# A change to a kernel

A Trainium2 kernel in Tile. Each change is traced through the code before it is run; then its result is given, and at the end why.

## The inputs

From the reference program:

~~~python
D_MODEL = 1024
BATCH = 1
SEQ = 1024
DEPTH = 1
N_META = 16
BLOCK = 128
WINDOW = 128
HEAD_DIM = 64
A_HEADS = D_MODEL // 256
A_V_DIM = 2 * HEAD_DIM
A_WIDTH = A_HEADS * A_V_DIM
B_HEADS = D_MODEL // 128
B_KV_HEADS = max(1, B_HEADS // 4)
B_GROUP = B_HEADS // B_KV_HEADS
B_WIDTH = B_HEADS * HEAD_DIM
D_FF = -(-8 * D_MODEL // (3 * 256)) * 256
EPS = 1e-6
QA_W = A_HEADS * 2 * HEAD_DIM
KA_W = A_HEADS * 2 * HEAD_DIM
VA_W = A_WIDTH
QB_W = B_WIDTH
KB_W = B_KV_HEADS * HEAD_DIM
VB_W = B_KV_HEADS * HEAD_DIM
GATE_W = D_MODEL
PROJ_W = QA_W + KA_W + VA_W + QB_W + KB_W + VB_W + 2 * GATE_W
kernel_name = "hybrid_diffattn_swa_gated_encoder"
_drawn_inputs = setup_inputs
def setup_inputs(seed: int = 0) -> dict:
    key = jax.random.key(seed)
    ks = jax.random.split(key, 20)
    def w(k, shape, fan_in):
        return jax.random.normal(k, shape, jnp.float32) * (fan_in ** -0.5)
    def gain(k, shape):
        return 1.0 + 0.02 * jax.random.normal(k, shape, jnp.float32)
    return {
        "x": jax.random.normal(ks[0], (BATCH, SEQ, D_MODEL), jnp.float32),
        "meta_tokens": jax.random.normal(ks[1], (N_META, D_MODEL), jnp.float32),
        "norm_mix": gain(ks[2], (DEPTH, D_MODEL)),
        "w_in": w(ks[3], (DEPTH, D_MODEL, PROJ_W), D_MODEL),
        "lambda_q1": 0.1 * jax.random.normal(ks[4], (DEPTH, HEAD_DIM), jnp.float32),
        "lambda_k1": 0.1 * jax.random.normal(ks[5], (DEPTH, HEAD_DIM), jnp.float32),
        "lambda_q2": 0.1 * jax.random.normal(ks[6], (DEPTH, HEAD_DIM), jnp.float32),
        "lambda_k2": 0.1 * jax.random.normal(ks[7], (DEPTH, HEAD_DIM), jnp.float32),
        "subln_gain": gain(ks[8], (DEPTH, A_V_DIM)),
        "sink_logits": 0.5 * jax.random.normal(ks[9], (DEPTH, B_HEADS), jnp.float32),
        "w_branch_a": w(ks[10], (DEPTH, A_WIDTH, D_MODEL), A_WIDTH),
        "w_branch_b": w(ks[11], (DEPTH, B_WIDTH, D_MODEL), B_WIDTH),
        "w_out": w(ks[12], (DEPTH, D_MODEL, D_MODEL), D_MODEL),
        "norm_ffn": gain(ks[13], (DEPTH, D_MODEL)),
        "w_ff_gate": w(ks[14], (DEPTH, D_MODEL, D_FF), D_MODEL),
        "w_ff_up": w(ks[15], (DEPTH, D_MODEL, D_FF), D_MODEL),
        "w_ff_down": w(ks[16], (DEPTH, D_FF, D_MODEL), D_FF),
        "norm_final": gain(ks[17], (D_MODEL,)),
    }
def setup_inputs(seed=0):
    import zlib
    import numpy as np
    out = dict(_drawn_inputs(seed))
    spreads = {}
    factors = {'norm_mix': 3.231,
     'lambda_k1': 3.904,
     'lambda_q2': 4.143,
     'subln_gain': 6.242,
     'sink_logits': 64.0,
     'norm_ffn': 3.974,
     'norm_final': 8.264}
    for name, (base, spread) in spreads.items():
        noise = np.random.default_rng([zlib.crc32(name.encode()), seed]).standard_normal(out[name].shape)
        drawn = base * np.exp(spread * noise) if base else spread * noise
        out[name] = __import__('jax').numpy.asarray(drawn.astype(out[name].dtype))
    for name, factor in factors.items():
        out[name] = (out[name] * factor).astype(out[name].dtype)
    return out
~~~

## The kernel

This version passes the check below.

~~~python
from contextlib import ExitStack
from itertools import chain
import concourse.bass as bass
import concourse.tile as tile
from concourse import mybir
from concourse.masks import make_identity
from concourse._compat import with_exitstack
F32 = mybir.dt.float32
F32R = mybir.dt.float32r
I32 = mybir.dt.int32
AF = mybir.ActivationFunctionType
ALU = mybir.AluOpType
AX = mybir.AxisListType
PSUM = bass.MemoryType.PSUM
DRAM = bass.MemoryType.DRAM
P = 128
S = 1024
D = 1024
NM = 16
L = S + NM
DC = D // P
NT = S // P
HD = 64
AH = 4
BH = 8
BG = 2
FF = 2816
NF = FF // P
EPS = 1e-6
LAMBDA_INIT = 0.2
FAR = 1e32
SC = 5
N_WAIT = 2
PP2 = 2
COMBINE_POOL = (0, 1, 2, 3)
SLOTS = "sgssngssgstgntgnt"
S_BUFS = (2, 2)
AT_BUFS = 2
G_BUFS = 2
HOLD = 36
GT_BUFS = 4
WB_BUFS = 3
RAW_BUFS = 2
G_HEAD = 4
G_FIRST = 18
QK_BUFS = 3
W_BUFS = 2
X_BUFS = 2
T_LAG = 1
LAG = 2
E_STEPS = 2
GROUP = 2
SCHED = dict(schedule_with_timeline_sim=True)
C_QA, C_KA, C_VA, C_QB, C_KB, C_VB, C_GA, C_GB = 0, 512, 1024, 1536, 2048, 2176, 2304, 3328
@with_exitstack
def encoder_block(ctx: ExitStack, tc: tile.TileContext, x, meta, norm_mix, w_in, lq1, lk1, lq2, lk2,
                  subln, sink, w_ba, w_bb, w_o, norm_ffn, w_g, w_u, w_d, norm_final, out, dbg=None):
    nc = tc.nc
    x = x[0]
    out = out[0]
    w_in, w_ba, w_bb, w_o = w_in[0], w_ba[0], w_bb[0], w_o[0]
    w_g, w_u, w_d = w_g[0], w_u[0], w_d[0]
    def f32(ap):
        return ap.bitcast(F32)
    def pool(name, side="left", space=None, bufs=1):
        kw = {} if space is None else {"space": space}
        if space is not DRAM:
            kw["reuse_waits"] = "tile"
        cm = tc.tile_pool(name=name, bufs=bufs, side=side, **kw)
        p = cm.__enter__()
        return p, lambda: cm.__exit__(None, None, None)
    const, close_const = pool("const")
    small, close_small = pool("small", bufs=4)
    dram, close_dram = pool("dram", space=DRAM)
    def bank(p, tag, name, bufs):
        return p.tile([P, 512], F32, tag=tag, name=name, bufs=bufs)
    qa_d = [dram.tile([2, P, S], F32, name=f"qa_d{h}") for h in range(AH)]
    ka_d = [dram.tile([2, P, L], F32, name=f"ka_d{h}") for h in range(AH)]
    va_d = [dram.tile([P, 2, 9, P], F32, name=f"va_d{h}") for h in range(AH)]
    g_d = [dram.tile([P, S], F32, name=f"g_d{i}") for i in range(16)]
    ya_d = [dram.tile([P, S], F32, name=f"ya_d{h}") for h in range(4)]
    yb_d = [dram.tile([P, S], F32, name=f"yb_d{h}") for h in range(4)]
    ident = const.tile([P, P], F32, name="ident")
    make_identity(nc, ident)
    ones = const.tile([P, 1], F32, name="ones")
    nc.gpsimd.memset(ones, 1.0)
    neg_half = const.tile([P, 4], F32, name="neg_half")
    nc.gpsimd.memset(neg_half, -0.5)
    def split(hi, lo, src, lo_eng):
        nc.scalar.activation(hi, src, AF.Copy)
        lo_eng.tensor_tensor(lo, src, f32(hi), ALU.subtract)
    def rstd_of(ss, n, parts, name):
        r = small.tile([P, 1], F32, tag="rstd", name=name)
        nc.gpsimd.tensor_scalar(r[:parts], ss, 1.0 / n, EPS, ALU.mult, ALU.add)
        nc.gpsimd.tensor_tensor(r[:parts], r[:parts], neg_half[:parts, 0:1], ALU.pow)
        return r
    def row(p, src, n, name):
        t = p.tile([P, n], F32, name=name, bufs=1)
        nc.sync.dma_start(t, src.broadcast_to([P, n]))
        return t
    def normed(p, src, parts, gain, name, tag="xn", bufs=2, on_pool=False):
        xn = p.tile([P, D], F32, tag=tag, name=f"xn_{name}", bufs=bufs)
        ss = small.tile([P, 1], F32, tag="ss", name=f"ss_{name}")
        nc.scalar.activation(xn[:parts], src, AF.Square, accum_out=ss[:parts])
        r = rstd_of(ss[:parts], D, parts, f"rstd_{name}")
        if on_pool:
            nc.gpsimd.tensor_scalar(xn[:parts], src, r[:parts], 1.0, ALU.mult, ALU.mult)
            nc.gpsimd.tensor_tensor(xn[:parts], xn[:parts], gain[:parts], ALU.mult)
        else:
            nc.vector.scalar_tensor_tensor(xn[:parts], src, r[:parts], gain[:parts], ALU.mult, ALU.mult)
        return xn
    def transposed(pp, xn, parts, hi, lo, at, name):
        for b in range(2):
            pt = pp(f"ptn_{name}_{b}").rearrange("p (c t) -> p c t", c=4)
            for c in range(4):
                k = 4 * b + c
                nc.tensor.transpose(pt[:, c, :parts], xn[:parts, k * P:(k + 1) * P], ident[:parts, :parts])
            h = hi[:, 4 * b:4 * b + 4, at:at + parts]
            nc.scalar.activation(h, pt[:, :, :parts], AF.Copy)
            nc.vector.tensor_tensor(lo[:, 4 * b:4 * b + 4, at:at + parts], pt[:, :, :parts], f32(h), ALU.subtract)
    acon, close_acon = pool("acon", "right")
    hpool, close_hpool = pool("hpool", "right")
    wpool, close_wpool = pool("wpool", "right")
    stage, close_stage = pool("stage", "right")
    psum2 = None
    psum1, close_psum1 = pool("psum1", space=PSUM)
    def pp_bank(name):
        return bank(psum1, "pp", name, 3 if psum1 is not psum2 else PP2)
    hT_hi = hpool.tile([P, DC, L], F32R, name="hT_hi")
    hT_lo = hpool.tile([P, DC, L], F32R, name="hT_lo")
    Q_CHUNKS = [(0, 512), (512, 512)]
    A_CHUNKS = [(0, 352), (352, 352), (704, 336)]
    KB_CHUNKS = [(0, 256), (256, 256), (512, 256), (768, 272)]
    QB_CHUNKS = [(0, 256), (256, 256), (512, 256), (768, 256)]
    K_CHUNKS = [(0, 384), (384, 384), (768, 272)]
    queue = []
    def prep(col, name, p=None):
        w = wpool.tile([P, DC, P], F32, tag="w", name=f"w_{name}", bufs=2)
        nc.sync.dma_start(w, w_in[:, col:col + P].rearrange("(c p) n -> p c n", p=P))
        p, bufs = (p, 1) if p else (wpool, W_BUFS)
        wh = p.tile([P, DC, P], F32R, tag="wh", name=f"wh_{name}", bufs=bufs)
        wl = p.tile([P, DC, P], F32R, tag="wl", name=f"wl_{name}", bufs=bufs)
        split(wh, wl, w, nc.gpsimd)
        return wh, wl
    order = [C_KB, C_QB, C_VB]
    for h in range(AH):
        order += [C_QA + h * P, C_KA + h * P, C_VA + h * P]
        if h == 1:
            order += [C_QB + 2 * P, C_QB + 3 * P]
    order += [C_GB + i * P for i in range(8)] + [C_GA + i * P for i in range(8)]
    prepped = {}
    def ensure(n):
        while order and len(prepped) < n:
            col = order.pop(0)
            prepped[col] = prep(col, f"c{col}")
    def project_steps(col, chunks, name, evac):
        wh, wl = prepped.pop(col)
        terms = [(wh, hT_hi), (wh, hT_lo), (wl, hT_hi)]
        for at, n in chunks:
            ps = pp_bank(f"pp_{name}_{at}")
            for c in range(DC):
                for i, (a, b) in enumerate(terms):
                    nc.tensor.matmul(ps[:, :n], a[:, c, :], b[:, c, at:at + n],
                                     start=(c == 0 and i == 0), stop=(c == DC - 1 and i == 2))
                if c == DC - 1:
                    evac(ps[:, :n], at, n)
                yield
    def project(col, chunks, name, evac):
        ensure(1)
        for _ in project_steps(col, chunks, name, evac):
            pass
        ensure(W_BUFS - 1)
    def evac_split(scale, consume):
        def run(ps, at, n):
            st = stage.tile([P, 2, 512], F32R, tag="qk", name="qk_stage", bufs=QK_BUFS)
            hi, lo = st[:, 0, :n], st[:, 1, :n]
            if scale is None:
                nc.scalar.activation(hi, ps, AF.Copy)
                nc.vector.tensor_tensor(lo, ps, f32(hi), ALU.subtract)
            else:
                nc.scalar.activation(hi, ps, AF.Copy, scale=scale)
                nc.vector.scalar_tensor_tensor(lo, ps, scale, f32(hi), ALU.mult, ALU.subtract)
            consume(f32(st), at, n)
        return run
    def project_v(col, name, evac):
        vt = bpool.tile([P, L + NM], F32, tag="vt", name=f"vt_{name}", bufs=1)
        project(col, K_CHUNKS, name, lambda ps, at, n: nc.scalar.copy(vt[:, at:at + n], ps))
        nc.vector.tensor_copy(vt[:, L:L + NM], vt[:, S:L])
        for b in range(3):
            nb = 4 if b < 2 else 1
            kp = P if b < 2 else 2 * NM
            pt = pp_bank(f"pv_{name}_{b}").rearrange("p (c t) -> p c t", c=4)
            for i in range(nb):
                k = 4 * b + i
                nc.tensor.transpose(pt[:kp, i, :], vt[:, k * P:k * P + kp], ident)
            evac(pt[:kp, :nb, :], 4 * b, nb, kp)
    bpool, close_bpool = pool("bpool")
    kb = [bpool.tile([P, 2, NT, 144], F32R, name=f"kb{g}") for g in range(BG)]
    vb = [bpool.tile([P, 9, P], F32R, name=f"vb{g}") for g in range(BG)]
    def kb_consume(st, at, n):
        b0, nb = at // P, n // P
        for g in range(BG):
            rows = slice(64 * g, 64 * g + 64)
            for hl in range(2):
                for var, dst in ((0, slice(64 * hl, 64 * hl + 64)), (1, slice(64 - 64 * hl, 128 - 64 * hl))):
                    nc.sync.dma_start(f32(kb[g])[dst, var, b0:b0 + nb, 0:P],
                                      st[rows, hl, :nb * P].rearrange("p (b k) -> p b k", k=P))
                    if n % P:
                        nc.sync.dma_start(f32(kb[g])[dst, var, :, P:144],
                                          st[rows, hl, nb * P:n].unsqueeze(1).broadcast_to([64, NT, NM]))
    def vb_evac(pt, k0, nb, kp):
        for g in range(BG):
            src = pt[:, :, 64 * g:64 * g + 64]
            hi = vb[g][:kp, k0:k0 + nb, 0:64]
            lo = vb[g][:kp, k0:k0 + nb, 64:128]
            nc.scalar.activation(hi, src, AF.Copy)
            nc.vector.tensor_tensor(lo, src, f32(hi), ALU.subtract)
    def new_qb(g):
        return bpool.tile([P, 4, S], F32R, tag="qb", name=f"qb{g}", bufs=1)
    def qb_steps(g, qb, jj):
        j = 2 * g + jj
        def consume(st, at, n):
            for par in range(2):
                for hl in range(2):
                    nc.sync.dma_start(f32(qb)[64 * hl:64 * hl + 64, 2 * jj + par, at:at + n],
                                      st[64 * par:64 * par + 64, hl, :n])
        return project_steps(C_QB + j * P, QB_CHUNKS if j < 2 else Q_CHUNKS, f"qb{j}", evac_split(qbs[:, j:j + 1], consume))
    def project_qb(g, qb):
        for jj in range(2):
            ensure(1)
            for _ in qb_steps(g, qb, jj):
                pass
            ensure(W_BUFS - 1)
    def attend_b(g, t, qb):
        nm = f"{g}_{t}"
        b0, b1 = max(t - 1, 0), min(t + 2, NT)
        nb = b1 - b0
        W = nb * 144
        j0 = b0 - t + 1
        tb = tbx[:, j0:j0 + nb, :].rearrange("p j k -> p (j k)")
        st = bpool.tile([P, 4, 432], F32, tag="bs", name=f"bs_{nm}", bufs=2)
        mn = small.tile([P, 4], F32, tag="bmn", name=f"bmn_{nm}")
        dn = small.tile([P, 4], F32, tag="bdn", name=f"bdn_{nm}")
        es = small.tile([P, 4], F32, tag="bes", name=f"bes_{nm}")
        hs = slice(4 * g, 4 * g + 4)
        for r in range(4):
            ps = bank(psum1, "bs", f"bps_{nm}_{r}", 2)
            for v in range(2):
                nc.tensor.matmul(ps[:, :W], qb[:, r, t * P:(t + 1) * P],
                                 kb[g][:, v, b0:b1, :].rearrange("p b k -> p (b k)"), start=(v == 0), stop=(v == 1))
            nc.vector.tensor_tensor_reduce(st[:, r, :W], ps[:, :W], tb, 2.0 ** -(4 * g + r + 1), nsink[:, 4 * g + r:4 * g + r + 1],
                                           ALU.add, ALU.min, mn[:, r:r + 1])
        nc.vector.tensor_tensor(es, mn, sinkb[:, hs], ALU.add)
        for r in range(4):
            nc.scalar.activation(st[:, r, :W], st[:, r, :W], AF.Exp, bias=mn[:, r:r + 1], scale=-1.0,
                                 accum_out=dn[:, r:r + 1])
        nc.scalar.activation(es, es, AF.Exp)
        nc.vector.tensor_tensor(dn, dn, es, ALU.add)
        nc.vector.reciprocal(dn, dn)
        for r in range(4):
            nc.gpsimd.tensor_scalar(st[:, r, :W], st[:, r, :W], dn[:, r:r + 1], 1.0, ALU.mult, ALU.mult)
        md = bpool.tile([P, 4, 2 * NM], F32, tag="bmd", name=f"bmd_{nm}", bufs=2)
        own = (t - b0) * 144 + P
        nc.gpsimd.tensor_copy(md.rearrange("p r (a k) -> p r a k", a=2),
                              st[:, :, own:own + NM].unsqueeze(2).broadcast_to([P, 4, 2, NM]))
        def finish():
            py = bank(psum1, "by", f"bpy_{nm}", 1)
            blocks = [(k, P, (k - b0) * 144) for k in range(b0, b1)] + [(8, 2 * NM, (t - b0) * 144 + P)]
            for k, kp, o in blocks:
                pt = bank(psum1, "bt", f"bpt_{nm}_{k}", 2).rearrange("p (r t) -> p r t", r=4)
                for r in range(4):
                    nc.tensor.transpose(pt[:kp, r, :], st[:, r, o:o + P] if k < 8 else md[:, r], ident)
                tr = bpool.tile([P, 2, 4, P], F32R, tag="btr", name=f"btr_{nm}_{k}", bufs=4)
                nc.scalar.activation(tr[:kp, 0], pt[:kp], AF.Copy)
                lo = tr[:, 1] if k < 8 else tr[:NM, 0]
                nc.vector.tensor_tensor(lo, pt[:lo.shape[0]], f32(tr[:lo.shape[0], 0]), ALU.subtract)
                for hl in range(2 if k < 8 else 1):
                    nc.tensor.matmul(py, vb[g][:kp, k, :], tr[:kp, hl].rearrange("p r t -> p (r t)"),
                                     start=(k == b0 and hl == 0), stop=(k == 8))
            y1 = bpool.tile([64, 512], F32, tag="by1", name=f"by1_{nm}", bufs=2)
            nc.scalar.copy(y1, py[64:128])
            nc.vector.tensor_tensor(y1, py[0:64], y1, ALU.add)
            for jj in range(2):
                for par in range(2):
                    r = 2 * jj + par
                    nc.sync.dma_start(yb_d[2 * g + jj][64 * par:64 * par + 64, t * P:(t + 1) * P],
                                      y1[:, r * P:(r + 1) * P])
        return finish
    qb = new_qb(0)
    qbs = acon.tile([P, 4], F32, name="qbs")
    for j in range(4):
        nc.gpsimd.memset(qbs[0:64, j:j + 1], -(2.0 ** (2 * j - 2)))
        nc.gpsimd.memset(qbs[64:128, j:j + 1], -(2.0 ** (2 * j - 1)))
    gmix = bpool.tile([P, D], F32, tag="bys", name="gmix", bufs=1)
    xts, xns, done, early = {}, {}, [], []
    def load_x(t):
        xts[t] = bpool.tile([P, D], F32, tag="btr", name=f"x_{t}", bufs=4)
        if t < NT:
            nc.sync.dma_start(xts[t], x[t * P:(t + 1) * P, :])
        else:
            nc.sync.dma_start(xts[t][:NM], meta)
    def norm_x(t):
        parts = P if t < NT else NM
        i = len(done)
        done.append(t)
        tag, bufs = ("vt", 1) if i % 3 == 2 else ("bs", 2)
        xns[t] = normed(bpool, xts.pop(t)[:parts], parts, gmix, f"a{t}", tag=tag, bufs=bufs)
    def turn_x(t):
        parts = P if t < NT else NM
        transposed(lambda name: bank(psum1, "bt", name, 2), xns.pop(t), parts, hT_hi, hT_lo, t * P, f"a{t}")
    def advance(n):
        while n > 0 and early:
            g, left = early[0]
            next(g)
            n -= 1
            if left == 1:
                early.pop(0)
            else:
                early[0] = (g, left - 1)
    load_x(0)
    nc.sync.dma_start(gmix, norm_mix.broadcast_to([P, D]))
    load_x(1)
    ensure(1)
    norm_x(0)
    load_x(2)
    norm_x(1)
    turn_x(0)
    ensure(2)
    load_x(3)
    norm_x(2)
    turn_x(1)
    p_kb = project_steps(C_KB, KB_CHUNKS, "kb", evac_split(None, kb_consume))
    p_q0 = qb_steps(0, qb, 0)
    p_q1 = qb_steps(0, qb, 1)
    prepped[C_QB + P] = prep(C_QB + P, "qbx", bpool)
    early += [(p_kb, DC), (p_q0, DC), (p_q1, DC)]
    advance(E_STEPS)
    load_x(NT)
    norm_x(3)
    turn_x(2)
    advance(E_STEPS)
    load_x(4)
    norm_x(4)
    turn_x(3)
    early += [(p_kb, DC), (p_q0, DC), (p_q1, DC)]
    advance(E_STEPS)
    load_x(5)
    norm_x(NT)
    norm_x(5)
    turn_x(4)
    advance(E_STEPS)
    load_x(6)
    norm_x(6)
    turn_x(NT)
    turn_x(5)
    early += [(p_kb, DC), (p_q0, DC), (p_q1, DC)]
    advance(E_STEPS)
    load_x(7)
    norm_x(7)
    turn_x(6)
    advance(E_STEPS)
    turn_x(7)
    early += [(p_kb, DC), (p_q0, DC), (p_q1, DC)]
    advance(100)
    dist = acon.tile([P, 1920], F32, name="dist")
    tbx = acon.tile([P, 3, 144], F32, name="tbx")
    for i in range(2):
        cols = slice(960 * i, 960 * i + 960)
        it = bpool.tile([P, 960], I32, tag="btr", name=f"it{i}", bufs=4)
        nc.gpsimd.iota(it, [[-1, 960]], base=896 - 960 * i, channel_multiplier=1)
        nc.vector.tensor_copy(dist[:, cols], it)
        neg = bpool.tile([P, 960], F32, tag="btr", name=f"neg{i}", bufs=4)
        nc.vector.tensor_scalar(neg, dist[:, cols], -1.0, None, ALU.mult)
        nc.vector.tensor_tensor(dist[:, cols], dist[:, cols], neg, ALU.max)
    far = bpool.tile([P, 384], F32, tag="btr", name="far", bufs=4)
    win = dist[:, 768:1152]
    nc.vector.tensor_scalar(far, win, 128.5, FAR, ALU.is_gt, ALU.mult)
    nc.vector.tensor_tensor(tbx[:, :, 0:P], win.rearrange("p (j k) -> p j k", j=3),
                            far.rearrange("p (j k) -> p j k", j=3), ALU.max)
    for j in range(3):
        nc.gpsimd.memset(tbx[:, j, P:144], 0.0 if j == 1 else FAR)
    no_dist = acon.tile([P, NM], F32, name="no_dist")
    nc.gpsimd.memset(no_dist, 0.0)
    far_a = acon.tile([P, 1], F32, name="far_a")
    nc.gpsimd.memset(far_a, 3e38)
    gsub = acon.tile([P, 1], F32, name="gsub")
    nc.sync.dma_start(gsub, subln.rearrange("o p -> p o"), allow_slow_non_contiguous=True)
    nc.vector.tensor_scalar(gsub, gsub, 1.0 - LAMBDA_INIT, None, ALU.mult)
    sinkb = acon.tile([P, BH], F32, name="sinkb")
    nc.sync.dma_start(sinkb, sink.broadcast_to([P, BH]))
    nsink = acon.tile([P, BH], F32, name="nsink")
    nc.vector.tensor_scalar(nsink, sinkb, -1.0, None, ALU.mult)
    neglam = acon.tile([P, 1], F32, name="neglam")
    lam_in = bpool.tile([P, 4, HD], F32, tag="by1", name="lam_in", bufs=2)
    for i, v in enumerate((lq1, lk1, lq2, lk2)):
        nc.sync.dma_start(lam_in[:, i, :], v.broadcast_to([P, HD]))
    lam_p = bpool.tile([P, 2, HD], F32, tag="bys", name="lam_p", bufs=1)
    nc.vector.tensor_tensor(lam_p, lam_in[:, 0::2, :], lam_in[:, 1::2, :], ALU.mult)
    lam_s = acon.tile([P, 2], F32, name="lam_s")
    nc.vector.tensor_reduce(lam_s, lam_p, AX.X, ALU.add)
    nc.scalar.activation(lam_s, lam_s, AF.Exp)
    nc.vector.tensor_scalar(neglam, lam_s[:, 1:2], lam_s[:, 0:1], LAMBDA_INIT, ALU.subtract, ALU.subtract)
    project_v(C_VB, "vb", vb_evac)
    def project_a(h):
        def q_consume(st, at, n):
            for m in range(2):
                nc.sync.dma_start(qa_d[h][m, :, at:at + n].rearrange("(a d) t -> d a t", a=2),
                                  st[64 * m:64 * m + 64, :, :n])
        def k_consume(st, at, n):
            for m in range(2):
                nc.sync.dma_start(ka_d[h][m, :, at:at + n].rearrange("(a d) t -> d a t", a=2),
                                  st[64 * m:64 * m + 64, :, :n])
        def va_evac(pt, k0, nb, kp):
            vs = stage.tile([P, 2, 4, P], F32R, tag="qk", name="va_stage", bufs=QK_BUFS)
            hi, lo = vs[:kp, 0, :nb, :], vs[:kp, 1, :nb, :]
            nc.scalar.activation(hi, pt, AF.Copy)
            nc.vector.tensor_tensor(lo, pt, f32(hi), ALU.subtract)
            nc.sync.dma_start(va_d[h][:kp, :, k0:k0 + nb, :], f32(vs)[:kp, :, :nb, :])
        project(C_QA + h * P, Q_CHUNKS, f"qa{h}", evac_split(-(2.0 ** (2 * h - 1)), q_consume))
        project(C_KA + h * P, K_CHUNKS, f"ka{h}", evac_split(None, k_consume))
        project_v(C_VA + h * P, f"va{h}", va_evac)
    def units_b(g, qb):
        pending = None
        for t in range(NT):
            nxt = attend_b(g, t, qb)
            if pending:
                pending()
            pending = nxt
        pending()
    units_b(0, qb)
    project_a(0)
    project_a(1)
    qb = new_qb(1)
    project_qb(1, qb)
    units_b(1, qb)
    project_a(2)
    project_a(3)
    close_bpool()
    close_psum1()
    def branch_w(p, o, src, nme):
        w = p.tile([P, 4, P], F32, tag="w", name=f"wbr{nme}_{o}", bufs=2)
        nc.sync.dma_start(w, src[:, o * P:(o + 1) * P].rearrange("(c p) n -> p c n", p=P))
        wh = p.tile([P, 2, 4, P], F32R, tag="wh", name=f"wbh{nme}_{o}", bufs=WB_BUFS)
        split(wh[:, 0], wh[:, 1], w, nc.gpsimd)
        return wh
    def branch_mm(ps, w, src, tk):
        for j in range(4):
            for n, (a, b) in enumerate(((0, 0), (0, 1), (1, 0))):
                nc.tensor.matmul(ps, w[:, a, j, :], src[j][:, b, tk],
                                 start=(j == 0 and n == 0), stop=(j == 3 and n == 2))
    def gate_steps():
        for i in range(16):
            def g_evac(ps, at, n, i=i):
                st = gstage.tile([P, 512], F32, tag="g", name="gate_stage", bufs=G_BUFS)
                nc.scalar.copy(st, ps)
                nc.sync.dma_start(g_d[i][:, at:at + n], st)
            ensure(1)
            col = (C_GB if i < 8 else C_GA) + (i % 8) * P
            for _ in project_steps(col, Q_CHUNKS, f"g{i}", g_evac):
                yield
            ensure(W_BUFS - 1)
    close_stage()
    gstage, close_stage = pool("gstage", "right")
    apool, close_apool = pool("apool")
    psum2, close_psum2 = pool("psum2", space=PSUM)
    psum1 = psum2
    def load_a(h):
        p = apool
        qs, ks = [None, None], [None, None]
        for m in (1, 0):
            q = qs[m] = p.tile([P, S], F32R, tag=f"q{m}", name=f"aq{h}_{m}")
            k = ks[m] = p.tile([P, 2, L], F32R, tag=f"k{m}", name=f"ak{h}_{m}")
            nc.sync.dma_start(f32(q), qa_d[h][m])
            nc.sync.dma_start(f32(k)[:, 0, :], ka_d[h][m])
            for hl in range(2):
                nc.sync.dma_start(f32(k)[64 - 64 * hl:128 - 64 * hl, 1, :], ka_d[h][m, 64 * hl:64 * hl + 64, :])
        v = p.tile([P, 2, 9, P], F32R, tag="v", name=f"av{h}")
        nc.sync.dma_start(f32(v)[:, :, 0:8, :], va_d[h][:, :, 0:8, :])
        nc.sync.dma_start(f32(v)[:2 * NM, 0, 8, :], va_d[h][:2 * NM, 0, 8, :])
        nc.sync.dma_start(f32(v)[2 * NM:3 * NM, 0, 8, :], va_d[h][:NM, 1, 8, :])
        return qs, ks, v
    def scores_a(h, t, ld, s):
        slope = 2.0 ** -(2 * (h + 1))
        qs, ks, _ = ld
        nm = f"{h}_{t}"
        mn = small.tile([P, 2, 4], F32, tag="amn", name=f"amn_{nm}")
        dn = small.tile([P, 2], F32, tag="adn", name=f"adn_{nm}")
        u0 = 896 - t * P
        for m in (1, 0):
            s[m] = apool.tile([P, L + 2 * NM], F32, tag=f"s{m}", name=f"as{m}_{nm}", bufs=S_BUFS[m])
            low = far_a
            for i, (k0, n) in enumerate(A_CHUNKS):
                ps = bank(psum2, "sc", f"aps_{nm}_{m}_{k0}", SC)
                for vv in range(2):
                    nc.tensor.matmul(ps[:, :n], qs[m][:, t * P:(t + 1) * P], ks[m][:, vv, k0:k0 + n],
                                     start=(vv == 0), stop=(vv == 1))
                parts = [(k0, min(k0 + n, S), dist[:, u0 + k0:u0 + min(k0 + n, S)])]
                if k0 + n > S:
                    parts.insert(0, (S, L, no_dist))
                for j, (a, b, far_by) in enumerate(parts):
                    nc.vector.tensor_tensor_reduce(s[m][:, a:b], ps[:, a - k0:b - k0], far_by, slope, low,
                                                   ALU.add, ALU.min, mn[:, m, i + j:i + j + 1])
                    low = mn[:, m, i + j:i + j + 1]
                if i < 2:
                    yield
            nc.scalar.activation(s[m][:, 0:L], s[m][:, 0:L], AF.Exp, bias=low, scale=-1.0, accum_out=dn[:, m:m + 1])
            nc.vector.reciprocal(dn[:, m:m + 1], dn[:, m:m + 1])
            if m:
                (nc.gpsimd if t % 4 in COMBINE_POOL else nc.vector).tensor_scalar(
                    s[1][:, 0:L], s[1][:, 0:L], dn[:, 1:2], neglam, ALU.mult, ALU.mult)
            yield
        nc.vector.scalar_tensor_tensor(s[0][:, 0:L], s[0][:, 0:L], dn[:, 0:1], s[1][:, 0:L], ALU.mult, ALU.add)
        nc.gpsimd.tensor_copy(s[0][:, L:L + 2 * NM].rearrange("p (a k) -> p a k", a=2),
                              s[0][:, S:L].unsqueeze(1).broadcast_to([P, 2, NM]))
    def transpose_a(h, t, s, at_):
        i = t % 2
        for b in range(3):
            nb = 4 if b < 2 else 1
            kp = P if b < 2 else 3 * NM
            pt = bank(psum2, "sc", f"apt_{h}_{t}_{b}", SC).rearrange("p (k t) -> p k t", k=4)
            for j in range(nb):
                k = 4 * b + j
                nc.tensor.transpose(pt[:kp, j, :], s[:, k * P:k * P + kp], ident)
            hi = at_[:kp, 4 * b:4 * b + nb, 0, i * P:(i + 1) * P]
            lo = at_[:, 4 * b:4 * b + nb, 1, i * P:(i + 1) * P] if b < 2 else hi[:NM]
            nc.scalar.activation(hi, pt[:kp, :nb], AF.Copy)
            nc.vector.tensor_tensor(lo, pt[:lo.shape[0], :nb], f32(hi)[:lo.shape[0]], ALU.subtract)
            yield
    def values_a(h, t, v, at_, py):
        cols = slice(t % 4 // 2 * 256, t % 4 // 2 * 256 + 256)
        for part in range(3):
            for k in range(3 * part, 3 * part + 3):
                kp = P if k < 8 else 3 * NM
                for j, (a, b) in enumerate(((0, 0), (0, 1), (1, 0)) if k < 8 else ((0, 0),)):
                    nc.tensor.matmul(py[:, cols], v[:kp, a, k, :], at_[:kp, k, b, :],
                                     start=(k == 0 and j == 0), stop=(k == 8))
            yield
    def normed_a(h, c, py):
        nm = f"{h}_{c}"
        ysq = apool.tile([P, 512], F32, tag="ysq", name=f"ysq_{nm}", bufs=1)
        nc.scalar.activation(ysq, py, AF.Square)
        yg = apool.tile([P, 512], F32, tag="yg", name=f"yg_{nm}", bufs=2)
        nc.scalar.activation(yg, py, AF.Copy, scale=gsub)
        yield
        pst = bank(psum2, "sc", f"apst_{nm}", SC)
        for i in range(4):
            nc.tensor.matmul(pst[:, i:i + 1], ysq[:, i * P:(i + 1) * P], ones, start=True, stop=True)
        f = small.tile([P, 4], F32, tag="af", name=f"af_{nm}", bufs=2)
        nc.vector.tensor_scalar(f, pst[:, 0:4], 1.0 / P, EPS, ALU.mult, ALU.add)
        nc.gpsimd.tensor_tensor(f, f, neg_half, ALU.pow)
        for _ in range(N_WAIT):
            yield
        pf = bank(psum2, "sc", f"apf_{nm}", SC)
        for i in range(4):
            nc.tensor.transpose(pf[:, i * P:(i + 1) * P], f[:, i:i + 1].broadcast_to([P, P]), ident)
        nc.vector.tensor_tensor(yg, yg, pf, ALU.mult)
        nc.sync.dma_start(ya_d[h][:, c * 512:c * 512 + 512], yg)
        yield
    gates = gate_steps()
    n_gates = [256 - HOLD]
    def fill(n):
        while n > 0 and n_gates[0] > 0:
            n, n_gates[0] = n - 1, n_gates[0] - 1
            next(gates, None)
    acc = [None]
    def turn(done):
        h, t, s, at_, v = done
        yield from transpose_a(h, t, s[0], at_)
    def later(done):
        h, t, s, at_, v = done
        if t % 4 == 1:
            acc[0] = bank(psum2, "acc", f"apy_{h}_{t}", 1)
        yield from values_a(h, t, v, at_, acc[0])
        if t % 4 == 3:
            yield from normed_a(h, t // 4, acc[0])
    order_pe = tc.manual_schedule(engines={mybir.EngineType.PE})
    order_pe.__enter__()
    tiles, turning, tail = [], iter(()), []
    def step_tail():
        while tail and next(tail[0], True):
            tail.pop(0)
    for n in range(AH * NT + T_LAG):
        scoring, turning = iter(()), iter(())
        if n < AH * NT:
            h, t = divmod(n, NT)
            if t == 0:
                ld = load_a(h)
                fill(G_HEAD if h else G_FIRST)
            if t % 2 == 0:
                at_ = apool.tile([P, 9, 2, 256], F32R, tag="at", name=f"at{h}_{t}", bufs=AT_BUFS)
            s = [None, None]
            tiles.append((h, t, s, at_, ld[2]))
            scoring = scores_a(h, t, ld, s)
        if n >= T_LAG:
            turning = turn(tiles[n - T_LAG])
        for what in SLOTS:
            if what == "s":
                next(scoring, None)
            elif what == "t":
                next(turning, None)
            elif what == "n":
                step_tail()
            else:
                fill(1)
        next(scoring, None)
        if n >= T_LAG and tiles[n - T_LAG][1] % 2:
            tail.append(later(tiles[n - T_LAG]))
    n_gates[0] += HOLD
    while tail:
        step_tail()
        fill(4)
    order_pe.__exit__(None, None, None)
    close_apool()
    fill(1000)
    ypool, close_ypool = pool("ypool")
    close_psum2()
    close_stage()
    close_wpool()
    close_hpool()
    close_acon()
    psum3, close_psum3 = pool("psum3", space=PSUM)
    def ps_bank(name):
        return bank(psum3, "bank", name, 8)
    ring, close_ring = pool("ring", "right")
    opool, close_opool = pool("opool", "right")
    def ring_tile(name):
        return ring.tile([P, 2, 2, DC, P], F32R, tag="w", name=name, bufs=2)
    wohs = [ring_tile(f"woh_{q}") for q in range(2)]
    tb = ypool.tile([P, DC, S], F32, name="tb")
    ybpool, close_yb = pool("ybpool")
    first_w = [branch_w(ypool, o, w_bb, "b") for o in range(2)]
    def load_y(p, src, nme):
        ys = []
        for j in range(4):
            raw = ypool.tile([P, S], F32, tag="raw", name=f"raw_{nme}{j}", bufs=RAW_BUFS)
            nc.sync.dma_start(raw, src[j])
            ys.append(p.tile([P, 2, S], F32R, name=f"{nme}{j}"))
            split(ys[j][:, 0], ys[j][:, 1], raw, nc.vector)
        return ys
    yb = load_y(ybpool, yb_d, "yb")
    def gated(i, o, half, w, src):
        tk = slice(half * 512, half * 512 + 512)
        gt = ypool.tile([P, 512], F32, tag="gt", name=f"gt_{i}_{o}_{half}", bufs=GT_BUFS)
        nc.sync.dma_start(gt, g_d[8 * i + o][:, tk])
        nc.scalar.activation(gt, gt, AF.Sigmoid)
        ps = ps_bank(f"ppa_{o}_{half}_{i}")
        branch_mm(ps, w, src, tk)
        return gt, ps, tk
    for o in range(DC):
        w = first_w[o] if o < 2 else branch_w(ypool, o, w_bb, "b")
        for half in range(2):
            gt, ps, tk = gated(0, o, half, w, yb)
            nc.vector.tensor_tensor(tb[:, o, tk], gt, ps, ALU.mult)
    close_yb()
    yapool, close_ya = pool("yapool")
    ya = load_y(yapool, ya_d, "ya")
    mpool, close_mpool = pool("mpool", "right")
    mT = mpool.tile([P, DC, 2, S], F32R, name="mT")
    for o in range(DC):
        w = branch_w(ypool, o, w_ba, "a")
        for half in range(2):
            gt, ps, tk = gated(1, o, half, w, ya)
            nc.vector.tensor_tensor(gt, gt, ps, ALU.mult)
            nc.gpsimd.tensor_tensor(gt, gt, tb[:, o, tk], ALU.add)
            split(mT[:, o, 0, tk], mT[:, o, 1, tk], gt, nc.vector)
    wos = []
    def prep_wo(q):
        cols = slice(q * 256, q * 256 + 256)
        wh = (wohs[q] if q < 2 else ring_tile(f"woh_{q}")).rearrange("p a b c n -> p a (b c n)").rearrange("p a (c n) -> p a c n", n=256)
        for c in range(0, DC, 4):
            w = ring.tile([P, 4, 256], F32, tag="xn", name=f"wo_{q}_{c}", bufs=X_BUFS)
            nc.sync.dma_start(w, w_o[c * P:(c + 4) * P, cols].rearrange("(c p) n -> p c n", p=P))
            split(wh[:, 0, c:c + 4], wh[:, 1, c:c + 4], w, nc.gpsimd)
        wos.append(wh)
    prep_wo(0)
    prep_wo(1)
    close_ya()
    close_ypool()
    h2pool, close_h2 = pool("h2pool")
    h2 = h2pool.tile([P, NT, D], F32, name="h2")
    for t in range(NT):
        nc.sync.dma_start(h2[:, t, :], x[t * P:(t + 1) * P, :])
    hnpool, close_hn = pool("hnpool")
    hn_hi = hnpool.tile([P, DC, S], F32R, name="hn_hi")
    hn_lo = hnpool.tile([P, DC, S], F32R, name="hn_lo")
    gffn = row(opool, norm_ffn, D, "gffn")
    def out_proj(t, q):
        ps = ps_bank(f"po_{q}_{t}")
        cols = slice(q * 256, q * 256 + 256)
        tk = slice(t * P, (t + 1) * P)
        for c in range(DC):
            for n, (a, b) in enumerate(((0, 0), (0, 1), (1, 0))):
                nc.tensor.matmul(ps[:, :256], mT[:, c, a, tk], wos[q][:, b, c, :],
                                 start=(c == 0 and n == 0), stop=(c == DC - 1 and n == 2))
        nc.vector.tensor_tensor(h2[:, t, cols], h2[:, t, cols], ps[:, :256], ALU.add)
    for t in range(NT):
        out_proj(t, 0)
    prep_wo(2)
    for t in range(NT):
        out_proj(t, 1)
    prep_wo(3)
    for t in range(NT):
        out_proj(t, 2)
    def prep_ff(f):
        wh = ring_tile(f"wff_{f}")
        for i, src in enumerate((w_g, w_u)):
            w = ring.tile([P, DC, P], F32, tag="xn", name=f"wf{i}_{f}", bufs=X_BUFS)
            nc.sync.dma_start(w, src[:, f * P:(f + 1) * P].rearrange("(c p) n -> p c n", p=P))
            split(wh[:, i, 0], wh[:, i, 1], w, nc.gpsimd)
        return wh
    ahead = prep_ff(0)
    xns = {}
    def turn_f(t):
        transposed(ps_bank, xns.pop(t), P, hn_hi, hn_lo, t * P, f"f{t}")
    order_pe = tc.manual_schedule(engines={mybir.EngineType.PE})
    order_pe.__enter__()
    for t in range(NT):
        out_proj(t, 3)
        if t >= LAG:
            turn_f(t - LAG)
        xns[t] = normed(ring, h2[:, t, :], P, gffn, f"f{t}", bufs=X_BUFS)
    close_mpool()
    close_opool()
    gpool, close_gpool = pool("gpool", "right")
    def prep_down(f):
        wd = gpool.tile([P, D], F32, tag="wd", name=f"wd_{f}", bufs=2)
        nc.sync.dma_start(wd, w_d[f * P:(f + 1) * P, :])
        wdh = gpool.tile([P, 2, D], F32R, tag="wdh", name=f"wdh_{f}", bufs=GROUP + 1)
        split(wdh[:, 0], wdh[:, 1], wd, nc.gpsimd)
        return wdh
    def gate_up(f, ws, act):
        for half in range(2):
            tk = slice(half * 512, half * 512 + 512)
            pgu = [ps_bank(f"pgu_{f}_{half}_{i}") for i in range(2)]
            for i in range(2):
                for c in range(DC):
                    for n, (a, b) in enumerate(((0, hn_hi), (0, hn_lo), (1, hn_hi))):
                        nc.tensor.matmul(pgu[i], ws[:, i, a, c, :], b[:, c, tk],
                                         start=(c == 0 and n == 0), stop=(c == DC - 1 and n == 2))
                if i == 0:
                    yield
            sg = gpool.tile([P, 512], F32, tag="sg", name=f"sg_{f}_{half}", bufs=2)
            nc.scalar.activation(sg, pgu[0], AF.Silu)
            nc.vector.tensor_tensor(sg, sg, pgu[1], ALU.mult)
            split(act[:, 0, tk], act[:, 1, tk], sg, nc.vector)
            yield
    def down(g0, acts, wds, t, after=None):
        tk = slice(t * P, (t + 1) * P)
        last = len(acts) - 1
        for half in range(2):
            cols = slice(half * 512, half * 512 + 512)
            ps = ps_bank(f"pd_{g0}_{t}_{half}")
            for i, (act, wdh) in enumerate(zip(acts, wds)):
                for n, (a, b) in enumerate(((0, 0), (0, 1), (1, 0))):
                    nc.tensor.matmul(ps, act[:, a, tk], wdh[:, b, cols],
                                     start=(i == 0 and n == 0), stop=(i == last and n == 2))
            nc.vector.tensor_tensor(h2[:, t, cols], h2[:, t, cols], ps, ALU.add)
            if after:
                after(half, cols)
    def finish(t):
        p, tag, bufs = (gpool, "wd", 2) if t % 2 else (ring, "xn", X_BUFS)
        o = p.tile([P, D], F32, tag=tag, name=f"o_{t}", bufs=bufs)
        ss = small.tile([P, 2], F32, tag="ss2", name=f"ss_o{t}")
        def square(half, cols):
            nc.scalar.activation(o[:, cols], h2[:, t, cols], AF.Square, accum_out=ss[:, half:half + 1])
        down(g0, acts, wds, t, square)
        r = small.tile([P, 1], F32, tag="rstd", name=f"rstd_o{t}")
        nc.vector.tensor_tensor(r, ss[:, 0:1], ss[:, 1:2], ALU.add)
        nc.vector.tensor_scalar(r, r, 1.0 / D, EPS, ALU.mult, ALU.add)
        nc.gpsimd.tensor_tensor(r, r, neg_half[:, 0:1], ALU.pow)
        if t < NT - 1:
            if t in (0, 2, 4):
                nc.scalar.activation(o, h2[:, t, :], AF.Copy, scale=r)
                nc.gpsimd.tensor_tensor(o, o, nfin, ALU.mult)
            else:
                nc.vector.scalar_tensor_tensor(o, h2[:, t, :], r, nfin, ALU.mult, ALU.mult)
            nc.sync.dma_start(out[t * P:(t + 1) * P, :], o)
        else:
            for i in range(2):
                cols = slice(i * 512, i * 512 + 512)
                nc.vector.scalar_tensor_tensor(o[:, cols], h2[:, t, cols], r, nfin[:, cols], ALU.mult, ALU.mult)
                nc.sync.dma_start(out[t * P:(t + 1) * P, cols], o[:, cols])
    acts, wds, g0 = [], [], 0
    late = list(range(NT - LAG, NT))
    for f in range(NF):
        ws, ahead = ahead, None
        wds.append(prep_down(f))
        acts.append(gpool.tile([P, 2, S], F32R, tag="act", name=f"act_{f}", bufs=GROUP + 1))
        for _ in gate_up(f, ws, acts[-1]):
            if late:
                turn_f(late.pop(0))
        if f == 0:
            order_pe.__exit__(None, None, None)
        if f + 1 < NF:
            ahead = prep_ff(f + 1)
        if len(acts) < GROUP and f + 1 < NF:
            continue
        if f + 1 == NF:
            nfin = row(gpool, norm_final.rearrange("(o n) -> o n", o=1), D, "nfin")
        for t in range(NT):
            if f + 1 < NF:
                down(g0, acts, wds, t)
            else:
                finish(t)
        acts, wds, g0 = [], [], f + 1
    for close in (close_gpool, close_ring, close_hn, close_h2, close_psum3, close_dram, close_small, close_const):
        close()
_INS = ['x', 'meta_tokens', 'norm_mix', 'w_in', 'lambda_q1', 'lambda_k1', 'lambda_q2', 'lambda_k2',
        'subln_gain', 'sink_logits', 'w_branch_a', 'w_branch_b', 'w_out', 'norm_ffn', 'w_ff_gate',
        'w_ff_up', 'w_ff_down', 'norm_final']
_OUTS = [((1, 1024, 1024), 'float32')]
def kernel(**inputs):
    import numpy as _np
    import concourse.bacc as _bacc
    import concourse.tile as _tile
    from concourse import mybir as _mybir
    from concourse.bass_utils import run_bass_kernel_spmd as _run
    nc = _bacc.Bacc("TRN2", target_bir_lowering=False, num_devices=1)
    arrays, args = {}, []
    for name in _INS:
        a = _np.ascontiguousarray(inputs[name])
        arrays[f"in_{name}_dram"] = a
        args.append(nc.dram_tensor(f"in_{name}_dram", a.shape, _mybir.dt.from_np(a.dtype), kind="ExternalInput").ap())
    for i, (shape, dtype) in enumerate(_OUTS):
        dt = _mybir.dt.from_np(_np.dtype(dtype))
        args.append(nc.dram_tensor(f"out_{i}_dram", shape, dt, kind="ExternalOutput").ap())
    with _tile.TileContext(nc, **SCHED) as tc:
        encoder_block(tc, *args)
    r = _run(nc, [arrays], core_ids=[0])
    got = tuple(r.results[0][f"out_{i}_dram"] for i in range(len(_OUTS)))
    return got[0]
~~~

## The check

Each version is built for the chip and then run in the instruction-level simulator with its race detector on. The run must end, and the outputs must be finite and agree with the reference within bounds. A version can fail by a data race, a semaphore race, a deadlock, NaN or inf, wrong values, a read of memory that it has not written, or a refusal by the build. The simulator fills memory that was never written with NaN and refuses most reads of bytes that still belong to an earlier tile. Tile gives a tile its slot at its first write; tiles of one tag take their slots in the order in which the code first writes them, while other ready work may be reordered; a deadlock over slots is found when the kernel is built.

## Change 1, to the kernel above

~~~diff
--- before.py
+++ after.py
@@ -30,25 +30,27 @@
 LAMBDA_INIT = 0.2
 FAR = 1e32
 SC = 5
-N_WAIT = 2
+N_WAIT = 3
 PP2 = 2
 COMBINE_POOL = (0, 1, 2, 3)
-SLOTS = "sgssngssgstgntgnt"
-S_BUFS = (2, 2)
+SLOTS = "tgsgsngstgsgsntnt"
+S_BUFS = (3, 2)
 AT_BUFS = 2
 G_BUFS = 2
 HOLD = 36
 GT_BUFS = 4
 WB_BUFS = 3
 RAW_BUFS = 2
-G_HEAD = 4
+G_HEAD = 6
 G_FIRST = 18
 QK_BUFS = 3
 W_BUFS = 2
 X_BUFS = 2
-T_LAG = 1
+T_LAG = 2
+V_AT = 2
+O_POOL = (0, 2, 4)
 LAG = 2
-E_STEPS = 2
+E_STEPS = 1
 GROUP = 2
 SCHED = dict(schedule_with_timeline_sim=True)
 C_QA, C_KA, C_VA, C_QB, C_KB, C_VB, C_GA, C_GB = 0, 512, 1024, 1536, 2048, 2176, 2304, 3328
@@ -144,7 +146,7 @@
         return wh, wl
     order = [C_KB, C_QB, C_VB]
     for h in range(AH):
-        order += [C_QA + h * P, C_KA + h * P, C_VA + h * P]
+        order += [C_QA + h * P, C_VA + h * P, C_KA + h * P]
         if h == 1:
             order += [C_QB + 2 * P, C_QB + 3 * P]
     order += [C_GB + i * P for i in range(8)] + [C_GA + i * P for i in range(8)]
@@ -153,6 +155,7 @@
         while order and len(prepped) < n:
             col = order.pop(0)
             prepped[col] = prep(col, f"c{col}")
+    turning_v = []
     def project_steps(col, chunks, name, evac):
         wh, wl = prepped.pop(col)
         terms = [(wh, hT_hi), (wh, hT_lo), (wl, hT_hi)]
@@ -167,8 +170,9 @@
                 yield
     def project(col, chunks, name, evac):
         ensure(1)
-        for _ in project_steps(col, chunks, name, evac):
-            pass
+        for i, _ in enumerate(project_steps(col, chunks, name, evac)):
+            if i % DC == V_AT and turning_v:
+                next(turning_v[0], None)
         ensure(W_BUFS - 1)
     def evac_split(scale, consume):
         def run(ps, at, n):
@@ -186,14 +190,21 @@
         vt = bpool.tile([P, L + NM], F32, tag="vt", name=f"vt_{name}", bufs=1)
         project(col, K_CHUNKS, name, lambda ps, at, n: nc.scalar.copy(vt[:, at:at + n], ps))
         nc.vector.tensor_copy(vt[:, L:L + NM], vt[:, S:L])
-        for b in range(3):
-            nb = 4 if b < 2 else 1
-            kp = P if b < 2 else 2 * NM
-            pt = pp_bank(f"pv_{name}_{b}").rearrange("p (c t) -> p c t", c=4)
-            for i in range(nb):
-                k = 4 * b + i
-                nc.tensor.transpose(pt[:kp, i, :], vt[:, k * P:k * P + kp], ident)
-            evac(pt[:kp, :nb, :], 4 * b, nb, kp)
+        def turn():
+            for b in range(3):
+                nb = 4 if b < 2 else 1
+                kp = P if b < 2 else 2 * NM
+                pt = pp_bank(f"pv_{name}_{b}").rearrange("p (c t) -> p c t", c=4)
+                for i in range(nb):
+                    k = 4 * b + i
+                    nc.tensor.transpose(pt[:kp, i, :], vt[:, k * P:k * P + kp], ident)
+                evac(pt[:kp, :nb, :], 4 * b, nb, kp)
+                yield
+        turning_v[:] = [turn()]
+    def flush_v():
+        for g in turning_v:
+            for _ in g:
+                pass
     bpool, close_bpool = pool("bpool")
     kb = [bpool.tile([P, 2, NT, 144], F32R, name=f"kb{g}") for g in range(BG)]
     vb = [bpool.tile([P, 9, P], F32R, name=f"vb{g}") for g in range(BG)]
@@ -401,6 +412,7 @@
     nc.scalar.activation(lam_s, lam_s, AF.Exp)
     nc.vector.tensor_scalar(neglam, lam_s[:, 1:2], lam_s[:, 0:1], LAMBDA_INIT, ALU.subtract, ALU.subtract)
     project_v(C_VB, "vb", vb_evac)
+    flush_v()
     def project_a(h):
         def q_consume(st, at, n):
             for m in range(2):
@@ -417,8 +429,8 @@
             nc.vector.tensor_tensor(lo, pt, f32(hi), ALU.subtract)
             nc.sync.dma_start(va_d[h][:kp, :, k0:k0 + nb, :], f32(vs)[:kp, :, :nb, :])
         project(C_QA + h * P, Q_CHUNKS, f"qa{h}", evac_split(-(2.0 ** (2 * h - 1)), q_consume))
+        project_v(C_VA + h * P, f"va{h}", va_evac)
         project(C_KA + h * P, K_CHUNKS, f"ka{h}", evac_split(None, k_consume))
-        project_v(C_VA + h * P, f"va{h}", va_evac)
     def units_b(g, qb):
         pending = None
         for t in range(NT):
@@ -435,6 +447,7 @@
     units_b(1, qb)
     project_a(2)
     project_a(3)
+    flush_v()
     close_bpool()
     close_psum1()
     def branch_w(p, o, src, nme):
@@ -769,7 +782,7 @@
         nc.vector.tensor_scalar(r, r, 1.0 / D, EPS, ALU.mult, ALU.add)
         nc.gpsimd.tensor_tensor(r, r, neg_half[:, 0:1], ALU.pow)
         if t < NT - 1:
-            if t in (0, 2, 4):
+            if t in O_POOL:
                 nc.scalar.activation(o, h2[:, t, :], AF.Copy, scale=r)
                 nc.gpsimd.tensor_tensor(o, o, nfin, ALU.mult)
             else:
~~~

### Trace

1. Hunks in order.
- Constants: `N_WAIT` 2→3, `SLOTS` to "tgsgsngstgsgsntnt", `S_BUFS` (3, 2), which gives tag `s0` a third slot, `G_HEAD` 6, `T_LAG` 2, new `V_AT` and `O_POOL`, `E_STEPS` 1.
- `order`: VA now comes before KA.
- `project_steps` is preceded by a new list `turning_v`.
- `project` advances a pending V turn at `i % DC == V_AT`.
- `project_v` wraps its transposes and `evac` (tag `vt`, PSUM tag `pp`) in a generator `turn`; `flush_v` is new.
- `flush_v()` is called after VB.
- `project_a`: V before K.
- `flush_v()` is called before `close_bpool`.
- `finish`: tests `O_POOL`.

2. `N_WAIT` 3 with the tail. `normed_a` now yields 1 + 3 + 1 = 5 times. The new SLOTS has three "n". Values of t=1 are appended at the end of n=3 and stepped in n=4. Values of t=3 are stepped in n=6, then `normed_a` takes three steps in n=7 and its last two in n=8. Values of t=5 take one step in n=8 and two in n=9, and t=7 takes n=10. `acc[0]` is allocated when t=5's generator starts, after both ACT reads of the previous bank were emitted. The single `acc` slot is therefore requested in a workable PE order.

3. SLOTS against the generators. Does each generator still reach its end? `transpose_a` yields three times, once after each block's work. The new string holds "t" at indices 0, 8, 14 and 16, four calls, so all three blocks are emitted.

`scores_a` needs a closer count. For each m, `if i < 2: yield` gives two yields and the `yield` after the reciprocal gives a third, six for both maps. The work after the m loop is
`nc.vector.scalar_tensor_tensor(s[0][:, 0:L], s[0][:, 0:L], dn[:, 0:1], s[1][:, 0:L], ALU.mult, ALU.add)`
followed by
`nc.gpsimd.tensor_copy(s[0][:, L:L + 2 * NM]...`.
Those two need a seventh `next`.

The old string "sgssngssgstgntgnt" has "s" at 0, 2, 3, 6, 7, 9, six calls, and `next(scoring, None)` after the loop made seven. The new string t,g,s,g,s,n,g,s,t,g,s,g,s,n,t,n,t has "s" at 2, 4, 7, 10, 12, which is five. With the call after the loop that is six.

4. First trip by hand, n=0, h=0, t=0. Call 1: m=1, chunk 0. Call 2: chunk 1. Call 3: chunk 2, Exp, reciprocal, scaling of `s[1]`. Call 4: m=0, chunk 0. Call 5: chunk 1. Call 6, after the SLOTS loop: chunk 2, Exp, reciprocal, then the yield that ends m=0. There the generator stands. Is it resumed elsewhere? The next trip begins `scoring, turning = iter(()), iter(())`; the old generator is held in no list, since `tiles` stores only `(h, t, s, at_, ld[2])`. So the combine and the copy are never emitted, on trip 0, on a middle trip such as n=16, or on the last scoring trip n=31.

5. Consequence for bytes. `s[m]` is `[P, L + 2 * NM]`, 1072 columns. The reduce and Exp write 0:1040. Columns 1040:1072 of `s[0]` were written only by the copy that is now lost. At n=2, `turn(tiles[0])` runs `transpose_a(h, t, s[0], at_)`. For b=2, k=8 and `kp = 3 * NM` = 48, so `s[:, k * P:k * P + kp]` reads columns 1024:1072. Its last 32 columns, 128 bytes per partition, have no writer under this tile. The slot lies in `apool`, opened on the left after `bpool` closed, so those bytes are either unwritten or left by an earlier tile. Either is a refused or NaN read. Independently of that, `s[0]` would hold unnormalised exponentials without the second map, giving wrong attention too.

6. `T_LAG` 2 and slots. `s[0]` of n is read at n+2, while n+1 and n+2 are live: three slots, supplied by `S_BUFS[0]`. For `at`, pair (0,1) is written in n=2 and 3 and consumed in n=4; pair (4,5) is first written in n=6. Pair (4,5) is consumed by n=9, and its slot is wanted in n=10. No cycle appears. Tag `v` has one slot: head 0's last values run in n=10, head 1's first values in n=12, and scores use only `q` and `k`, so the delayed V load blocks no needed score.

7. Space. `apool` is q 8192, k 16640, v 9216, s 5 × 4288 = 21440, at 36864, ysq 2048, yg 4096: 98496 bytes. With `hpool` 66560, `wpool` 24576, `gstage` 4096, `acon` about 9700, and small and const tiles near 1700, the sum is about 205100. The Trainium skill's SBUF page leaves about 208 KiB, 212992 bytes, usable. Roughly 7,700 bytes remain.

8. `G_HEAD` and `E_STEPS`. `fill` is capped by `n_gates`, and `fill(1000)` only drains `gates` with a default, so the gate count still completes. `early` receives four groups of 24 = 96 steps; fewer are taken early, and `advance(100)` takes the rest. Chunks move only later, after their `turn_x`.

9. V turning. Projecting KA over three `K_CHUNKS` gives 24 yields, with `i % 8 == 2` at 2, 10 and 18: three advances for three blocks, all before the next `vt` tile. `va_stage` shares tag `qk` with the K stages, in emission order. `flush_v` empties VB before `units_b`. `prepped.pop(col)` agrees with the new `order`, VA before KA. `O_POOL` has the same members as before.

10. Weighing. The dropped seventh resume is certain on every schedule, and its first visible effect is head 0, tile 0's third transpose reading columns that nothing wrote. Wrong attention values would only be seen later, at the outputs. NaN turning up is the near alternative if the read itself is let through. The forecast is a failure by a read of unwritten or foreign bytes.

Verdict before the run: it reads memory that it has not written, or goes out of bounds (chance of passing: 2 in 100).

### Result

The version produced NaN or inf.

~~~text
NonfiniteError: apt_0_1_2_3761 has 2048 nan elements, 33.33333333333333%
~~~

## Trying a fix

Steps 3 to 5 found it. `apt_0_1_2` is head 0, tile 1, block 2: 48 × 128 = 6144 elements, and 2048 NaN are as many as half of the 32 rows from columns 1040:1072 hold. With the single call after the loop kept, `SLOTS` needs six "s"; adding one keeps the rest of the string.

~~~diff
--- before.py
+++ after.py
@@ -34,5 +34,5 @@
 PP2 = 2
 COMBINE_POOL = (0, 1, 2, 3)
-SLOTS = "tgsgsngstgsgsntnt"
+SLOTS = "tgsgsngsstgsgsntnt"
 S_BUFS = (3, 2)
 AT_BUFS = 2
~~~

Six "s" and the call after the loop make seven resumes, so the combine and the copy into columns 1040:1072 are emitted before the transposes two trips later. The counts of "t", "n" and "g" stay 4, 3 and 5, and no tile grows. The new risk is the shifted TensorE order over the five `sc` banks; their readers wait on nothing later in that order. A second fault hidden behind the NaN is possible but unlikely. Chance of passing: 90 in 100.

The patched version passed the check.

The run confirms that one more "s" in `SLOTS` is enough; the patched version was not run on a chip. The patch cures the fault and gives up no other part of the change. The message gives only a count, so the placing of the NaN inside columns 1040:1072 is likely, not shown. The run took all hunks together and proves none alone. `for _ in scoring:` after the loop would mend it too.

## Why change 1 failed

The deciding rule comes from the code: a generator's tail is emitted only if it is resumed past its last yield. `scores_a` yields six times and keeps its combine and its copy for a seventh resume. Before the change, six "s" and the closing `next(scoring, None)` protected these lines. A chip would be harmed too: without the combine, `s[0]` is unnormalised and lacks the second map, and stale columns enter the values matmul.

The trace in hindsight. The forecast named the right fault, the read of the unwritten columns, but not the outcome: the read was let through and the run failed by NaN, which step 10 gave only as the near alternative.

Steps 3 and 4 decided it and hold.

Step 10 is not borne out in "its first visible effect is head 0, tile 0's third transpose": the message names tile 1. Tile 0's same read also lacked its writer but was not reported, likely because its slot held finite bytes from closed pools. Step 5's "Either is a refused or NaN read" is too wide: only half of the elements in those 32 columns can have been NaN in the read that was reported.

The wrong attention values of step 5 share the cause; the patched version emits the combine and does not have them. The slot and space sums of steps 6 and 7 are not contradicted.

To carry over. When a string of slots drives a generator that emits instructions, count its resumes, the closing call included, against its yields plus one, and look for work after the last yield.
